# A change to a kernel

A Trainium2 kernel in raw Bass. Each change is traced through the code before it is run; then its result is given, and at the end why.

## The inputs

From the reference program:

~~~python
D_MODEL = 1024
BATCH = 1
SEQ = 512
DEPTH = 2
HEAD_DIM = 64
N_A_LAYERS = DEPTH // 2
N_B_LAYERS = DEPTH - N_A_LAYERS
MAIN_W = (3 * D_MODEL) // 4
DIFF_HEADS = MAIN_W // (2 * HEAD_DIM)
DIFF_W = DIFF_HEADS * 2 * HEAD_DIM
SB_HEADS = MAIN_W // HEAD_DIM
SB_W = SB_HEADS * HEAD_DIM
MEM_HEADS = 4
MEM_LEN = 256
MEM_W = D_MODEL - MAIN_W
MEM_HEAD_DIM = MEM_W // MEM_HEADS
MIX_W = DIFF_W + MEM_W
A_IN = 3 * DIFF_W + MEM_W + MIX_W
B_IN = SB_W + MEM_W + MIX_W
ROPE_DIM = HEAD_DIM // 4
ROPE_THETA = 500000.0
BLOCK = 128
EPS = 1e-6
CHUNK = 64
GM_WIDTH = 1024
GM_GROUPS = 4
GM_BLOCK = 128
MLA_HEADS = 8
MLA_NOPE = 128
MLA_ROPE = 64
MLA_VDIM = 128
MLA_QK_DIM = MLA_NOPE + MLA_ROPE
MLA_Q_RANK = 384
MLA_KV_RANK = 256
MLA_WIDTH = MLA_HEADS * MLA_VDIM
ROPE_THETA_2 = 10000.0
Q_BLOCK = 128
LRU_WIDTH = 1280
LRU_BLOCKS = 16
LRU_BW = LRU_WIDTH // LRU_BLOCKS
LRU_C = 8.0
CONV_W = 4
N_IN = sum(IN_SIZES)
_drawn_inputs = setup_inputs
def setup_inputs(seed=0):
    out = dict(first_inputs(seed))
    for name, value in second_inputs(seed + 1).items():
        if name != "x":
            out[name + "_2"] = value
    return out
def setup_inputs(seed=0):
    import zlib
    import numpy as np
    out = dict(_drawn_inputs(seed))
    spreads = {}
    factors = {'a_q_norm': 4.754,
     'a_k_norm': 4.111,
     'a_lambda_q1': 3.3,
     'a_lambda_k2': 8.0,
     'a_subln': 3.773,
     'kv_norm': 5.679,
     'b_norm': 5.498,
     'mem_norm': 8.0,
     'mem_q_norm': 8.0,
     'mem_k_norm': 8.0,
     'gm_ln_g_2': 40.288,
     'gm_ln_b_2': 42.424,
     'gm_bs_2': 36.8,
     'mla_q_norm_g_2': 23.371,
     'mla_kv_norm_g_2': 22.996,
     'lru_b_a_2': 64.0,
     'lru_b_x_2': 64.0,
     'post_norm_g_2': 23.032,
     'lru_conv_w_2': 4.9,
     'lru_conv_b_2': 8.0,
     'lru_w_a_2': 8.0,
     'lru_w_x_2': 8.0,
     'lru_lambda_2': 8.0,
     'w_proj_c_2': 4.444}
    for name, (base, spread) in spreads.items():
        noise = np.random.default_rng([zlib.crc32(name.encode()), seed]).standard_normal(out[name].shape)
        drawn = base * np.exp(spread * noise) if base else spread * noise
        out[name] = __import__('jax').numpy.asarray(drawn.astype(out[name].dtype))
    for name, factor in factors.items():
        out[name] = (out[name] * factor).astype(out[name].dtype)
    return out
~~~

## The kernel

This version passes the check below. Parts that the changes do not touch are left out, as marked.

~~~python
import math
import numpy as np
import concourse.bass as bass
from concourse import mybir
FP32 = mybir.dt.float32
FP32R = mybir.dt.float32r
INT32 = mybir.dt.int32
BF16 = mybir.dt.bfloat16
ACT = mybir.ActivationFunctionType
ALU = mybir.AluOpType
AX_X = mybir.AxisListType.X
P = 128
SEQ, DM = 512, 1024
KT = DM // P
TB = SEQ // P
HD = 64
MAIN = 768
MT = MAIN // P
DH = 6
SH = 12
MEM = 256
MH = 4
LAYERS = 2
LH = 8
QR, KVR = 3, 2
# ... lines 26 to 36 left out
    at, k = 8 * (t // 5), t % 5
# ... lines 38 to 44 left out
def names(prefix, n):
    return [f"{prefix}{i}" for i in range(n)]
# ... lines 47 to 53 stand in the diff
    out, at = [], 0
    for d in range(KT):
        out.append(f"{s}.merge{d}")
# ... lines 57 to 72 left out
def beside_latent():
    gate = lambda t: [(2, None)] * 3 + [(2, ("zb", t))]
# ... lines 75 to 81 left out
    at, out = 0, {}
# ... lines 83 to 96 left out
class Signals:
# ... lines 98 to 101 left out
    def sem(self, kind):
        if kind not in self.sems:
            self.sems[kind] = self.nc.alloc_semaphore(f"{self.section}_{kind}")
            self.counts[kind] = 0
        return self.sems[kind]
    def mark(self, kind, *keys):
        sem = self.sem(kind)
        self.counts[kind] += 1
        for key in keys:
            self.plan[key, self.section] = (kind, self.counts[kind])
        return sem, 1
    def after(self, *key):
        if not self.rehearsed:
            return self.sem("rehearsal"), 1
        kind, count = self.rehearsed[key, self.section]
        return self.sem(kind), count
# ... lines 118 to 122 left out
        self.signals, self.part = signals, part
    def named(self, key):
        return key if key[0] in self.COUNTED else (self.part, *key)
    def mark(self, kind, *keys):
        return self.signals.mark(kind, *[self.named(k) for k in keys])
    def after(self, *key):
        return self.signals.after(*self.named(key))
def build(nc, stream, x_in, mem_in, pos_in, const_in, tables_in, first_in, layer_in, rows_in, ws_in, out, plans):
    base = -(-nc.sbuf_base // 64) * 64
    cursor = [0]
    def place(name, at, shape, dt=FP32):
# ... lines 134 to 137 left out
        at = cursor[0]
# ... lines 139 to 151 left out
    sq = sb("sq", [P, 2, SEQ])
# ... lines 153 to 161 left out
    raw = sb("raw", [P, 2, SEQ])
    nrm = sb("nrm", [P, 2, SEQ])
    rot = sb("rot", [P, 2, SEQ])
    gate = sb("gate", [P, 2, SEQ])
# ... lines 166 to 169 left out
    km, vm = place("km", at_1, [P, 2, 2, MEM]), place("vm", at_1 + 1024, [P, 2, 2, MEM])
    qm, yf1 = place("qm", at_1 + 2048, [P, 2, SEQ]), place("yf1", at_1 + 3072, [P, KT, SEQ])
    memraw, mem_inv = place("memraw", at_1 + 7168, [P, KT, MEM]), place("mem_inv", at_1 + 10496, [P, MEM])
    mh = place("mh", at_1 + 3072, [P, KT, 2, MEM], FP32R)
# ... lines 174 to 176 left out
    q1, k1 = place("q1", at_y, [P, MT, SEQ]), place("k1", at_y + 3072, [P, MT, SEQ])
    v1 = place("v1", at_y + 6144, [P, TB, MAIN])
# ... lines 179 to 198 left out
    proj = [bank("proj0"), bank("proj1")]
# ... lines 200 to 204 left out
    def c(name, n=P):
        return const[:, CONST_COLS[name]:CONST_COLS[name] + n]
# ... lines 207 to 226 left out
    first = Part(signals, "first")
# ... lines 228 to 260 left out
            self.end = n
    def unit_of(kind, t, e):
# ... lines 263 to 272 stand in the diff
                    f(*steps[z + d])
            if 0 <= z < len(steps):
                now(steps[z - 1] if z else None, *steps[z])
            for f, d, of in after:
                if 0 <= z - d < len(steps):
                    kind, _, t, e, i = steps[z - d]
                    if kind == of and i == TB - 1 and e == len(tiles_of(kind)[t]) - 1:
                        f(kind, t)
    def keys(kind, i):
        return MEM if kind == "mem" else P * (i + 1)
    def maps(kind):
        return 2 if kind == "diff" else 1
# ... lines 285 to 288 left out
    def b_gate(t):
        return yf2[:, t, :] if t < 6 else qk[0][t - 6][:, :]
# ... lines 291 to 296 left out
        at = (SEQ if kind == "mem" else SEQ - P) * kb
# ... lines 298 to 305 left out
        at = SEQ - wide
# ... lines 307 to 326 left out
            self.n = dict.fromkeys(("job", "sq", "norm", "turn", "head", "step", "map", "unit", "tile", "gate"), 0)
        def next(self, what):
            self.n[what] += 1
            return self.n[what] - 1
    def sp_program(sp):
# ... lines 332 to 340 left out
        sp.dma_start(gate[:, 0, 0:3 * P], const_in[:, N_KEPT:N_CONST]).then_inc(late_consts, 16)
# ... lines 342 to 359 left out
    def pe_program(pe):
# ... lines 361 to 396 left out
        def job_units(S, C, W, pairs, cols=SEQ, at=None, n=0):
            j = C.next("job")
            at = (j % 2 if n < 2 else n) if at is None else at
            bank_ = proj[at] if at < 2 else lru_bank(j, n)
# ... lines 401 to 403 left out
            for i, (name, lhsT, rhs, key) in enumerate(pairs):
                W.need(name)
                if key is not None:
                    pe.wait_ge(*S.after(*key))
# ... lines 408 to 414 left out
        def job(S, C, W, pairs, cols=SEQ, n=0):
# ... lines 416 to 423 left out
        def full(S, C, W, name, src, key, cols=SEQ, release_=True):
            s = W.slot(name)
            job(S, C, W, [(name, s(k * P, k * P + P), both(src, k, 0, cols), key(k) if key else None)
                          for k in range(KT)], cols)
            if release_:
                W.finish(name)
        def tokens(S, C, W, slots, src, key, width, blocks, first_tile=0, reads=False, places=None):
            j0 = C.n["job"]
            per = SLOT // width
            for n, name in enumerate(slots):
                s = W.slot(name)
                W.need(name)
                for b in range(blocks):
                    if n == 0 and places:
                        pe.wait_ge(*S.after("read", last_at.get(places[b], j0 - 1)))
                        last_at[places[b]] = j0 + b
                    elif n == 0:
                        hold(S, j0 + b, b)
                    o = (token_bank(j0 + b, b) if not places else lru_bank(0, places[b]))[:, 0:width]
                    for k in range(per):
                        tile = first_tile + n * per + k
                        if b == 0 and key:
                            pe.wait_ge(*S.after(*key(tile)))
                        begun, ins = products(o, both(src, tile, b * P, b * P + P), s(k * width, k * width + width),
                                              n == 0 and k == 0, n == len(slots) - 1 and k == per - 1)
                        if b == k == 0:
                            release(W, begun)
                    if n == len(slots) - 1:
                        ins.then_inc(*S.mark("projected", ("job", C.next("job"))))
                        plans["released", j0 + b] = W.gone
# ... lines 454 to 465 stand in the diff
                hold(S, j0 + b, b)
                begun = term(b, 0, 0, 0, True)
                term(b, 0, 1, 0)
# ... lines 469 to 479 stand in the diff
                    if k == KT - 1:
                        release(W, begun)
# ... lines 482 to 491 stand in the diff
            m = C.next("norm")
            if m:
                pe.wait_ge(*S.after("sums_used", m - 1))
            if between:
                between(0)
            for i in range(n):
                if between and i + 1 < n:
                    between(i + 1)
                t = C.next("sq")
                pe.wait_ge(*S.after("sq", t))
                ins = mm(stat[:, 0:cols], weights, sq[:, t % 2, 0:cols], i == 0, i == n - 1)
                ins.then_inc(*S.mark("summed", ("sq_used", t), ("sums", m)))
        def added_squares(S, C, tag, between):
# ... lines 505 to 512 left out
            for i in (t - 1, t):
                pe.wait_ge(*S.after("sq", i))
                mm(stat[:, :], c("ones"), sq[:, i % 2, :], False, i == t)\
                    .then_inc(*S.mark("summed", ("sq_used", i), *([("sums", m)] if i == t else [])))
        def turn(S, C, swap, n):
            m = C.next("turn")
            pe.wait_ge(*S.after("nrm", n))
            if m:
                pe.wait_ge(*S.after("turned_used", m - 1))
            mm(turned[:, :], swap, nrm[:, n % 2, :], True, True).then_inc(*S.mark("turned", ("turned", m)))
        def heads(S, C, W, jobs, rotate, cols=SEQ, together=None, between=None):
            n0 = C.n["head"]
            C.n["head"] += len(jobs)
            def rotated(i):
                if 0 <= i < rotate:
                    turn(S, C, c("swap_a"), n0 + i)
            def summed():
                squares(S, C, c("heads"), 1, cols)
            if together:
                together()
                pe.wait_ge(late_consts, 16 * N_LATE)
                summed()
# ... lines 535 to 549 stand in the diff
                if i == len(jobs) and between:
                    between()
                if i:
                    summed()
        def attention(S, C, parts, after=(), gates=None, begin=None):
            kinds = list(parts)
# ... lines 556 to 558 left out
            if C.n["turn"]:
                pe.wait_ge(*S.after("turned_used", C.n["turn"] - 1))
# ... lines 561 to 583 left out
            def now(previous, kind, z, t, e, i):
# ... lines 585 to 588 left out
                src = prob2[:, s % 4, :] if kind == "mla" else prob1[:, 2 * (s % 4) + (kind == "stick"), :]
# ... lines 590 to 619 left out
            def tile_done(kind, t):
                if late and late[0][1] == t and late[0][0] == kind:
# ... lines 622 to 628 stand in the diff
        W = Stream()
        W.enter(FIRST, 0)
# ... lines 631 to 635 left out
        ins.then_inc(*S.mark("summed", ("sums", m)))
        def memory_squares(a, z):
            for k in range(a, z):
                pe.wait_ge(*S.after("mem_sq", k))
# ... lines 640 to 666 stand in the diff
                tokens(S, C, W, names("b.v", 4), h, hkey, 512, TB, reads=True)
                hkey = lambda k: ("h", "b", k)
                heads(S, C, W, [lambda n=n: full(S, C, W, n, h, hkey) for n in names("b.qm", 2)], 0,
                      between=lambda: full(S, C, W, "b.q0", h, hkey))
# ... lines 671 to 673 left out
            pe.wait_ge(*S.after("values_ready", s))
            gates = gate_jobs(S, C, W, names(s + ".gate", KT))
# ... lines 676 to 689 left out
            def memory_values():
                tokens(S, C, W, names("mem0.v", 2), mh, None, MEM, 2, places=(0, 5))
                pe.wait_ge(*S.after("vm", 0, 1))
                pe.wait_ge(*S.after("heads_ready", "m0"))
            def last_queries():
# ... lines 695 to 699 left out
                pe.wait_ge(*S.after("vm", 1, 1))
# ... lines 701 to 704 left out
            else:
                attention(S, C, {"stick": (stick_ops, lambda t, e, kb: v1[:, kb, t * P + HD * e:t * P + HD * e + HD]),
                                 "mem": mem_part}, gates=gates, begin=last_queries)
            for _ in range(2):
                next(gates)
            def outs(d):
# ... lines 711 to 716 stand in the diff
            m = C.next("norm")
            pe.wait_ge(*S.after("sums_used", m - 1))
            C.n["sq"] += n
            pe.wait_ge(*S.after("added", tag))
            mm(stat[:, :], c("ones"), src, True, True).then_inc(*S.mark("summed", ("sums", m)))
        for l in range(LAYERS):
            S = layers[l]
            W.enter(LAYER, NF + l * NL)
            hkey = lambda k: ("h", k)
# ... lines 726 to 736 left out
            def up_units(b0, n, first_in_, at=None, place=0):
# ... lines 738 to 745 left out
                else:
                    W.finish_at(W.at[f"up{r}"])
            def up(b0, n, first_in_, at=None, place=0):
                for _ in up_units(b0, n, first_in_, at, place):
# ... lines 750 to 763 stand in the diff
                up(22, QR, 0, place=4)
                up(22 + QR, QR, 0, at=0)
                up(28, KVR, QR, place=5)
                up(28 + KVR, KVR, QR, place=7)
# ... lines 768 to 783 left out
            pe.wait_ge(*S.after("values_ready"))
# ... lines 785 to 790 left out
            attention(S, C, {"mla": (mla_ops, lambda t, e, kb: v2[:, kb, (2 * t + e) * P:(2 * t + e) * P + P])},
                      gates=beside_units(), begin=second_pair)
# ... lines 793 to 827 left out
            def lru_gates(half):
                def block(k):
# ... lines 830 to 837 left out
                for g in range(2):
                    jobs = []
                    for k in range(4):
# ... lines 841 to 844 left out
                        begun, _ = products(jobs[k][1], w, both(y, t0 + k, 0, SEQ), True, False)
# ... lines 846 to 858 left out
                jobs = [opened(8), opened(9)]
                def across(pairs, start, stop):
                    for n, (g, k) in pairs:
                        w = block(12 + n)
                        for term, (u, v) in enumerate(TERMS):
                            for low in range(2):
                                rows_ = slice(HD * low, HD * low + HD)
                                j, bank_ = jobs[(g + low) % 2]
# ... lines 867 to 875 left out
                                elif (n, term) == (pairs[-1][0], 2):
                                    ins.then_inc(*S.mark("rows_summed", ("rows_summed", half)))
# ... lines 878 to 881 left out
                pe.wait_ge(*S.after("rows_summed", half))
# ... lines 883 to 914 left out
    def act_program(act):
        loaded = [None]
# ... lines 917 to 921 left out
        def feed(upto):
            for p in range(fed[0], min(upto, SLOTS)):
                act.wait_ge(*slot_arrival(p))
                if p >= RING:
                    act.wait_ge(slots_used, p + 1 - RING)
                for a in (0, SLOT // 2):
                    nc.scalar.activation(upper[:, p % RING, a:a + SLOT // 2], slot_source(p)[:, a:a + SLOT // 2], ACT.Copy)\
                        .then_inc(split_upper, 1)
                fed[0] = p + 1
        wanted = [0]
        def next_job(S, C, later=False):
            j = C.next("job")
            wanted[0] = plans.get(("released", j + 1 if later == "gate" else j), 0) + RING
            if not later:
                feed(wanted[0])
# ... lines 937 to 949 stand in the diff
                    act.wait_ge(*S.after("sq_used", t - 2))
                if key is not None:
                    act.wait_ge(*S.after(*key))
                nc.scalar.activation(sq[:, t % 2, 0:cols], src, ACT.Square).then_inc(*S.mark("squared", ("sq", t)))
            if jobs:
                feed(wanted[0])
            root(S, C, scale, cols, alone=cols == SEQ)
        def root(S, C, scale, cols=SEQ, half=0, alone=False):
            root_begun(S, C, scale, cols, half, alone)
            root_ended(S, C, cols)
        def root_begun(S, C, scale, cols=SEQ, half=0, alone=False):
# ... lines 961 to 967 left out
            if not alone:
                if m > half:
                    act.wait_ge(*S.after("half_var_used", m - 1 - half))
                nc.scalar.activation(half_var[:, half * cols:half * cols + cols], stat[:, 0:cols], ACT.Identity,
                                     bias=small[:, 1:2], scale=-0.5 * scale).then_inc(*S.mark("rooted", ("sums_used", m)))
        def root_ended(S, C, cols=SEQ, square=None):
# ... lines 974 to 977 left out
            if square is not None:
                act.wait_ge(*S.after("std", m))
                nc.scalar.activation(square, std[:, m % 2, 0:cols], ACT.Square).then_inc(*S.mark("rooted", ("std_sq", m)))
# ... lines 981 to 987 stand in the diff
                        act.wait_ge(*S.after("raw_used", k - 2))
                    nc.scalar.activation(raw[:, k % 2, 0:cols], bank_[:, 0:cols], ACT.Copy)\
                        .then_inc(*S.mark("raw_copied", ("raw", k)))
                    if t >= 2:
                        act.wait_ge(*S.after("sq_used", t - 2))
                    nc.scalar.activation(sq[:, t % 2, 0:cols], bank_[:, 0:cols], ACT.Square)\
                        .then_inc(*S.mark("squared", ("sq", t), ("read", j)))
                if i == n and between:
                    between()
                if i:
                    root(S, C, 1.0 / HD, cols, half=int(cols == MEM and i == 2))
        def take(S, C, dst, func=ACT.Copy, cols=SEQ, keys_=(), waits=(), block=0, bank_=None, used=True, later=False, **more):
            j = next_job(S, C, later)
            if func != ACT.Copy:
                loaded[0] = None
            act.wait_ge(*S.after("job", j))
            for key in waits:
                act.wait_ge(*S.after(*key))
            src = token_bank(j, block) if bank_ is None else bank_
            nc.scalar.activation(dst, src[:, 0:cols], func, **more)\
                .then_inc(*S.mark("taken", *([("read", j)] if used else []), *keys_))
        def take_gate(S, C, func, block=0):
# ... lines 1010 to 1016 stand in the diff
                return prob2[:, s % 4, :] if kind == "mla" else prob1[:, 2 * (s % 4) + m, :]
            def free(s):
# ... lines 1019 to 1028 left out
            def exps(kind, z, t, e, i):
# ... lines 1030 to 1032 left out
                for m in range(maps(kind)):
                    b = at.map[kind] + z * maps(kind) + m
                    act.wait_ge(*S.after("max", b))
                    nc.scalar.activation(prob(kind, s, m)[:, 0:n], scores4[b % 4][:, 0:n], ACT.Exp,
                                         bias=small[:, 16 + b % 4:17 + b % 4],
                                         scale=(P + HD) ** -0.5 if kind == "mla" else HD ** -0.5,
                                         accum_out=small[:, 20 + b % 4:21 + b % 4])\
                        .then_inc(*S.mark("exps", ("exp", b), ("score_used", b)))
            def now(previous, kind, z, t, e, i):
# ... lines 1042 to 1050 left out
                nk = keys(kind, i) // P
                dst = pt_blocks(kind, u, i, nk)
# ... lines 1053 to 1058 stand in the diff
            if kinds[0] in ("stick", "mla"):
                act.wait_ge(*S.after("std_used", C.n["norm"] - 1))
            run(kinds, [(breaks, 3, kind) if kind == "stick" else (exps, 2, kind) for kind in kinds], now,
                list(after) or [(lambda kind, t: None, 1, kinds[0])], begin)
            C.n["unit"], C.n["map"] = at.end["unit"], at.end["map"]
# ... lines 1064 to 1069 stand in the diff
        tables()
        for k in range(KT):
            if k % 2 == 0:
                act.wait_ge(x_loaded[k // 2], 16)
            nc.scalar.activation(x_sq[:, k, :], x[:, k, :], ACT.Square).then_inc(*S.mark("squared", ("x_sq", k)))
        feed(2)
        root(S, C, 1.0 / DM, alone=True)
        feed(RING)
# ... lines 1078 to 1085 stand in the diff
        for l, s in enumerate("ab"):
            if s == "a":
                heads(S, C, 2 * MT + 2, together=True)
                act.wait_ge(*S.after("mem_sums"))
                nc.scalar.activation(mem_inv[:, :], mix[:, 0:MEM], ACT.Ln, bias=small[:, 0:1], scale=1.0 / DM)\
                    .then_inc(*S.mark("rooted", ("mem_ln",)))
                act.wait_ge(*S.after("mem_ln"))
# ... lines 1093 to 1105 stand in the diff
                nc.scalar.activation(small[:, 10:12], ptp[:, 0:2], ACT.Exp).then_inc(*S.mark("lam_exps", ("lam_exps",)))
                heads(S, C, 2, MEM)
# ... lines 1108 to 1112 left out
            def mix_square(kind, t):
                k = C.next("sq")
                act.wait_ge(*S.after("mix", t))
                if k >= 2:
                    act.wait_ge(*S.after("sq_used", k - 2))
                nc.scalar.activation(sq[:, k % 2, :], mix[:, :], ACT.Square)\
                    .then_inc(*S.mark("squared", ("sq", k)))
# ... lines 1120 to 1126 left out
            def silu(t):
                loaded[0] = None
                act.wait_ge(*S.after("raw_gate", s, t))
                nc.scalar.activation(yf1[:, t, :], yf1[:, t, :], ACT.Silu).then_inc(*S.mark("taken", ("silu", s, t)))
            def last_queries():
                take(S, C, q1[:, MT - 1, :], bank_=proj[0], keys_=[("q_last", s)])
            if s == "a":
                tables()
                attention(S, C, ["diff", "mem"], [(mix_square, 1, "diff"), (lambda kind, t: root_begun(S, C, 1.0 / P), 2, "diff"),
                                                  (lambda kind, t: root_ended(S, C, square=yf1[:, KT - 1, :]), 3, "diff")],
                          raw_gate, begin=lambda: memory_values(0, (proj[0], mix)))
# ... lines 1138 to 1141 left out
            loaded[0] = None
            take(S, C, yf1[:, KT - 1, :], ACT.Silu, keys_=[("silu", s, KT - 1)], bank_=proj[0], later=True)
            for t in range(1 if s == "a" else MT, MT + 1):
                silu(t)
# ... lines 1146 to 1152 stand in the diff
            tables()
            plans["squares_at", (l, "c")] = C.n["sq"]
            for n in range(QR + KVR):
                k = QR + n if n < KVR else n - KVR
                j, t = next_job(S, C), C.next("sq")
                bank_ = token_bank(j, n if n < 4 else 0)
# ... lines 1159 to 1161 left out
                if t >= 2:
                    act.wait_ge(*S.after("sq_used", t - 2))
                nc.scalar.activation(sq[:, t % 2, :], bank_[:, :], ACT.Square)\
                    .then_inc(*S.mark("squared", ("sq", t), ("read", j)))
            root(S, C, 1.0 / (P * KVR), alone=True)
            head0 = C.n["head"]
            def take_head():
                k = C.next("head")
                take(S, C, nrm[:, k % 2, :], keys_=[("nrm", k)], waits=[("nrm_used", k - 2)] if k >= head0 + 2 else [])
# ... lines 1171 to 1181 left out
            for hd in range(2):
                take(S, C, kn(hd)[:, :], keys_=[("qk", 0)])
            def second_pair():
                take(S, C, qn(2)[:, :], bank_=ptp)
                take(S, C, qn(3)[:, :], bank_=proj[0])
# ... lines 1187 to 1192 stand in the diff
                    old = [("score", map0 + 23)] if t >= 6 else []
# ... lines 1194 to 1210 stand in the diff
                    next_job(S, C)
            act.wait_ge(*S.after("unit", C.n["unit"] - 1))
            act.wait_ge(*S.after("mix_used", 2 * MT + 4 + (LH // 2) * (l + 1) - 1))
# ... lines 1214 to 1227 left out
            for d in range(KT):
                take(S, C, raw[:, d % 2, :], keys_=[("u", d)], waits=[("u_used", d - 2)] if d >= 2 else [])
# ... lines 1230 to 1235 left out
            nc.scalar.activation(lam8[:, 0, :], lam8[:, 0, :], ACT.Exp, scale=-1.0).then_inc(*S.mark("rates", ("rate1",)))
# ... lines 1237 to 1239 left out
            for t in range(LT):
                take(S, C, xpad[:, t % 2, 3:3 + SEQ], keys_=[("xraw", t)],
                     waits=[("xraw_used", t - 2)] if t >= 2 else [("u_used", KT - 1)])
            act.wait_ge(*S.after("rates"))
            act.wait_ge(*S.after("std_used", C.n["norm"] - 1))
            for half in range(2):
                t0 = 5 * half
                for n in range(10):
                    t = t0 + (n % 4 if n < 8 else 4)
                    bank_ = lru_bank(C.n["job"], n)
                    if n in (0, 1, 2, 3, 8):
                        take(S, C, state[:, t, :], ACT.Sigmoid, keys_=[("r", t)], bias=lc(l, "b_a", t), bank_=bank_)
                    else:
                        take(S, C, ig[:, t % 4, :], ACT.Sigmoid, keys_=[("ig", t)],
                             waits=[("gx", t - 4)] if t >= 4 else [], bias=lc(l, "b_x", t), bank_=bank_)
            tables()
            ahead = C.n["job"]
# ... lines 1257 to 1266 left out
            for t in range(LT):
                loaded[0] = None
                act.wait_ge(*S.after("rest", t))
# ... lines 1270 to 1275 left out
            for t in range(LT):
                take(S, C, sq[:, t % 2, :], ACT.Silu, keys_=[("z_gate", t)], waits=[("z_gate_used", t - 2)] if t >= 2 else [])
# ... lines 1278 to 1281 left out
            for d in range(KT):
# ... lines 1283 to 1286 left out
                if t >= 2 and d >= 2:
                    act.wait_ge(*S.after("sq_used", t - 2))
                nc.scalar.activation(sq[:, t % 2, :], proj[j % 2][:, :], ACT.Square)\
                    .then_inc(*S.mark("squared", ("sq", t), ("read", j)))
# ... lines 1291 to 1294 left out
            for d in range(SUMMED):
                act.wait_ge(*S.after("x_sum", d))
                nc.scalar.activation(x[:, d, :], sum_bank(d), ACT.Copy).then_inc(*S.mark("taken", ("x", d)))
    def dve_program(dve):
        chain = [0]
        def link(S, ins, *keys_):
            chain[0] += 1
            ins.then_inc(*S.mark("vector", ("v", chain[0]), *keys_))
            dve.wait_ge(*S.after("v", chain[0]))
        step = link
        def inverse(S, C, cols=SEQ, half=0, alone=None, into=None):
# ... lines 1306 to 1325 left out
        def norm_in(S, C, dst, src, gain, tag, inv=None, cols=SEQ, keep=None, free=None, aside=lambda k: None, own=False):
# ... lines 1327 to 1361 left out
        def heads(S, C, dsts, gains, rotated, ready, cols=SEQ):
            for _ in head_units(S, C, dsts, gains, rotated, ready, cols):
                pass
        def head_units(S, C, dsts, gains, rotated, ready, cols=SEQ):
            n0 = C.n["head"]
# ... lines 1367 to 1378 left out
        def attention(S, C, finish, aside=lambda kind, z: None, gates=None):
            kinds = list(finish)
            scores4, ptps = beside if gates else apart
            at = Bases(C, kinds)
            def scale(kind):
# ... lines 1384 to 1386 left out
            def sticks(kind, z, t, e, i):
                s, b, n = at.step[kind] + z, at.map[kind] + z, keys(kind, i)
                rest, beta = prob(kind, s, 0), prob(kind, s, 1)
# ... lines 1390 to 1419 left out
            def now(previous, kind, z, t, e, i):
# ... lines 1421 to 1424 left out
            ahead = []
# ... lines 1426 to 1434 left out
        def gated(S, dst, tile, *key, of=mix):
            dve.wait_ge(*S.after("mix", tile))
            dve.wait_ge(*S.after("silu", *key))
            link(S, nc.vector.tensor_tensor(dst, of[:, :], dst, ALU.mult), ("mix_used", tile))
        def gated_pair(S, t, tile):
            dve.wait_ge(*S.after("mix", tile))
            for e in range(2):
                dve.wait_ge(*S.after("silu", "b", 2 * t + e))
                link(S, nc.vector.tensor_tensor(yf2[:, 2 * t + e, :], mix_of("mla", t, e)[:, :], b_gate(2 * t + e), ALU.mult),
                     *([("mix_used", tile)] if e else []))
        S, C = first, Counts()
# ... lines 1446 to 1462 left out
        def remainder(w, k):
# ... lines 1464 to 1466 left out
            link(S, nc.vector.scalar_tensor_tensor(out=r, in0=k, scalar=-c2, in1=r, op0=ALU.mult, op1=ALU.add))
            yield
# ... lines 1469 to 1475 stand in the diff
            link(S, nc.vector.tensor_tensor(x_sq[:, 2 * i + 1, :], x_sq[:, 2 * i + 1, :], x_sq[:, 2 * i, :], ALU.add),
                 ("x_pair", i))
        for _ in remainder(0, turns(0, 0.25)):
            pass
# ... lines 1480 to 1501 stand in the diff
            if s == "a":
                heads(S, C, [q1[:, t, :] for t in range(MT)] + [k1[:, t, :] for t in range(MT)] + [qm[:, t, :] for t in range(2)],
# ... lines 1504 to 1524 left out
                link(S, nc.vector.memset(small[:, 11:12], 1.0))
                for _ in memory(0):
                    pass
# ... lines 1528 to 1534 stand in the diff
                last = C.n["job"] - 1
                norm_in(S, C, h, x, lambda k: fc("b_norm", k), ("b",), inv,
                        free=lambda k: ("tiles_read", k // 2) if k < KT - 2 else ("job", last))
                heads(S, C, [qm[:, t, :] for t in range(2)], [fc("mem_q", l)] * 2, 0, [("heads_ready", s)] * 2)
# ... lines 1539 to 1569 left out
                                      "mem": lambda t, tile: None}, split_main, by_gate)
            for k in range(MT if s == "a" else 0):
                dve.wait_ge(*S.after("silu", s, k))
                link(S, nc.vector.tensor_tensor(tmp[:, :], k1[:, k, :], yf1[:, k, :], ALU.mult))
                split(S, y[:, k, :, :], tmp[:, :], ("y", s, k))
            gated(S, yf1[:, MT, :], at.tile["mem"], s, MT)
            split(S, y[:, MT, :, :], yf1[:, MT, :], ("y", s, MT))
            gated(S, yf1[:, MT + 1, :], at.tile["mem"] + 1, s, MT + 1, of=stat)
# ... lines 1578 to 1592 stand in the diff
            S = layers[l]
            norm_in(S, C, h, x, lambda k: lc(l, "pre", k), (), inv, own=True)
# ... lines 1595 to 1597 left out
            def add_latent(tag, acc, a, n):
                for t in range(sq0 + a + 1, sq0 + a + n):
                    two = t == sq0 + a + 1
                    dve.wait_ge(*S.after("sq", t))
# ... lines 1602 to 1630 left out
            attention(S, C, {"mla": lambda t, tile: gated_pair(S, t, tile)}, early, gates=lambda kind, t: None)
            for k in range(5, KT):
                split_b(k)
            def out_and_merge(s):
                for d in range(KT):
                    C.next("job")
                    g, j = C.next("gate"), C.next("job")
                    dve.wait_ge(*S.after("gate", g))
# ... lines 1639 to 1665 left out
            for d in range(KT):
# ... lines 1667 to 1675 left out
                dve.wait_ge(*S.after("gate", g))
# ... lines 1677 to 1686 left out
            for t in range(LT):
                C.next("job")
                dve.wait_ge(*S.after("xraw", t))
                src, dst = xpad[:, t % 2, :], tmp[:, :]
# ... lines 1691 to 1708 left out
                step(S, nc.vector.tensor_scalar(m, m, 0.0, None, ALU.max), ("rest", t))
# ... lines 1710 to 1739 left out
    with nc.Block() as block:
        @block.sync
        def _(sp):
            sp_program(sp)
        @block.gpsimd
        def _(pool):
            pool_program(pool)
        @block.tensor
        def _(pe):
            pe_program(pe)
        @block.scalar
        def _(act):
            act_program(act)
        @block.vector
        def _(dve):
# ... lines 1755 to 1842 left out
        for half in range(2):
# ... lines 1844 to 1892 left out
    for _ in range(2):
# ... lines 1894 to 1898 left out
~~~

## The check

Each version is built for the chip and then run in the instruction-level simulator with its race detector on. The run must end, and the outputs must be finite and agree with the reference within bounds. A version can fail by a data race, a semaphore race, a deadlock, NaN or inf, wrong values, a read of memory that it has not written, or a refusal by the build. The simulator fills memory that was never written with NaN and refuses most reads of bytes that still belong to an earlier tile.

## Change 1, to the kernel above

~~~diff
--- before.py
+++ after.py
@@ -47,7 +47,7 @@
 def first_stream():
     mem = lambda l: names(f"mem{l}.k", 2) + names(f"mem{l}.v", 2)
     out = names("a.q", MT) + names("a.k", MT) + names("a.qm", 2) + names("a.v", 6) + mem(0)
-    out += names("a.gate", KT) + names("a.out", KT) + mem(1)
+    out += names("a.gate", KT) + names("a.out", 4) + ["mem1.k0", "a.out4", "mem1.k1"] + names("a.out", KT)[5:] + mem(1)[2:]
     out += names("b.k", MT) + ["b.v4", "b.v5"] + names("b.v", 4) + names("b.qm", 2) + names("b.q", MT)
     return out + names("b.gate", KT) + names("b.out", KT)
 def branch_out(s, blocks):
@@ -263,10 +263,10 @@
         return t * len(tiles_of(kind)[0]) + e
     def lead(kind):
         return 3
-    def run(kinds, ahead, now, after, begin=None):
+    def run(kinds, ahead, now, after, begin=None, at=0):
         steps = [step for kind in kinds for step in steps_of(kind)]
         for z in range(-max(d for _, d, _ in ahead), len(steps) + max(d for _, d, _ in after)):
-            if z == 0 and begin:
+            if begin and z == at:
                 begin()
             for f, d, kind in ahead:
                 if 0 <= z + d < len(steps) and steps[z + d][0] == kind:
@@ -454,12 +454,12 @@
                     elif reads and b == blocks - 1:
                         ins.then_inc(*S.mark("tiles_read", ("tiles_read", n)))
                 W.finish(name)
-        def group(S, C, W, slots, src, key, behind=0):
+        def group(S, C, W, slots, src, key, joins=(0, 0, 0, 0)):
             j0 = C.n["job"]
-            ahead = len(slots) - behind
+            ahead = [b for b in range(len(slots)) if joins[b] == 0]
             def term(b, k, w, v, start=False, stop=False):
                 return mm(token_bank(j0 + b, b)[:, :], W.slot(slots[b])(k * P, k * P + P)[w], src[:, k, v, :], start, stop)
-            for b in range(ahead):
+            for b in ahead:
                 W.need(slots[b])
                 if b == 0:
                     pe.wait_ge(*S.after(*(("h_upper", *key(0)[1:-1]) if key(0)[0] == "h" else key(0))))
@@ -469,11 +469,13 @@
                 if b == 0:
                     release(W, begun)
             pe.wait_ge(*S.after(*key(0)))
-            for b in range(ahead):
+            for b in ahead:
                 term(b, 0, 0, 1)
             for k in range(1, KT):
                 pe.wait_ge(*S.after(*key(k)))
-                for b in range(len(slots) if k > 1 else ahead):
+                for b in range(len(slots)):
+                    if joins[b] >= k:
+                        continue
                     begun = term(b, k, 0, 0)
                     term(b, k, 0, 1)
                     ins = term(b, k, 1, 0, stop=k == KT - 1)
@@ -482,10 +484,12 @@
                         ins.then_inc(*S.mark("projected", ("job", C.next("job"))))
                         plans["released", j0 + b] = W.gone
                         W.finish(slots[b])
-                for b in range(ahead, len(slots) if k == 1 else ahead):
+                for b in range(len(slots)):
+                    if joins[b] != k:
+                        continue
                     W.need(slots[b])
                     hold(S, j0 + b, b)
-                    for q in range(2):
+                    for q in range(k + 1):
                         for w, v in TERMS:
                             term(b, q, w, v, q == 0 and (w, v) == TERMS[0])
         def squares(S, C, weights, n, cols=SEQ, between=None):
@@ -535,15 +539,16 @@
                 memory_squares(0, KT // 2)
                 summed()
                 memory_squares(KT // 2, KT)
+                jobs[4]()
+                rotated(0)
                 summed()
-                rotated(0)
-                jobs[4]()
-                summed()
-                rotated(1)
-                jobs[5]()
-                rotated(2)
-                summed()
-            for i in range(6 if together else 0, len(jobs) + 1):
+                for i in range(5, len(jobs) + 2):
+                    if i < len(jobs):
+                        jobs[i]()
+                    rotated(i - 4)
+                    summed()
+                return
+            for i in range(len(jobs) + 1):
                 if i < len(jobs):
                     jobs[i]()
                 rotated(i - 3)
@@ -622,7 +627,7 @@
                     mixing()
                 C.next("tile")
             run(kinds, [(scores, lead(kind), kind) for kind in kinds], now,
-                [(tile_done, 1, kind) for kind in kinds] + list(after), begin)
+                [(tile_done, 1, kind) for kind in kinds] + list(after), begin, -1 if maps(kinds[0]) == 2 else 0)
             C.n["unit"] = at.end["unit"]
             pe.wait_ge(*S.after("score_used", C.n["map"] - 1))
         S, C = first, Counts()
@@ -640,27 +645,29 @@
                 ins = mm(mix[:, 0:MEM], c("ones"), mem_sq[:, k, :], k == 0, k == KT - 1)
             if z == KT:
                 ins.then_inc(*S.mark("summed", ("mem_sums",)))
-        def memory(l):
-            hkey = lambda k: ("h", f"mem{l}", k)
-            heads(S, C, W, [lambda i=i: full(S, C, W, f"mem{l}.k{i}", mh, hkey, MEM) for i in range(2)], 0, MEM,
-                  between=(lambda: tokens(S, C, W, names("mem1.v", 2), mh, hkey, MEM, 2)) if l else None)
+        mem_key = lambda l: lambda k: ("h", f"mem{l}", k)
+        def memory_keys(l, i):
+            full(S, C, W, f"mem{l}.k{i}", mh, mem_key(l), MEM)
         for l, s in enumerate("ab"):
             t_ = "a" if s == "a" else "kv"
             hkey = lambda k, t_=t_: ("h", t_, k)
             if s == "a":
                 heads(S, C, W, [lambda n=n: full(S, C, W, n, h, hkey)
                                 for n in names("a.q", MT) + names("a.k", MT) + names("a.qm", 2)], 2 * MT,
-                      together=lambda: group(S, C, W, names("a.q", 4), h, hkey, 1))
+                      together=lambda: group(S, C, W, names("a.q", 4), h, hkey, (0, 0, 0, 1)))
                 tokens(S, C, W, names("a.v", 4), h, hkey, 512, TB)
                 tokens(S, C, W, ["a.v4", "a.v5"], h, hkey, 256, TB)
                 pe.wait_ge(*S.after("lam_rows"))
                 nc.tensor.matmul(ptp[:, 0:2], c("ones")[0:HD, :], small[0:HD, 8:10], start=True, stop=True)\
                     .then_inc(*S.mark("lam_summed", ("lam_summed",)))
-                memory(0)
+                heads(S, C, W, [lambda i=i: memory_keys(0, i) for i in range(2)], 0, MEM)
                 pe.wait_ge(*S.after("lam_exps"))
             else:
-                memory(1)
-                group(S, C, W, names("b.k", 4), h, hkey, 1)
+                C.n["head"] += 2
+                tokens(S, C, W, names("mem1.v", 2), mh, mem_key(1), MEM, 2)
+                squares(S, C, c("heads"), 1, MEM)
+                group(S, C, W, names("b.k", 4), h, hkey, (0, 0, 1, 3))
+                squares(S, C, c("heads"), 1, MEM)
                 for n in names("b.k", MT)[4:]:
                     full(S, C, W, n, h, hkey)
                 tokens(S, C, W, ["b.v4", "b.v5"], h, hkey, 256, TB)
@@ -711,6 +718,8 @@
                 if d == 0:
                     group(S, C, W, names(f"{s}.out", 4), y, lambda k: ("y", s, k))
                 elif d >= 4:
+                    if s == "a" and d < 6:
+                        memory_keys(1, d - 4)
                     full(S, C, W, f"{s}.out{d}", y, None)
             added_squares(S, C, s, outs)
         def latent_sum(tag, n, src):
@@ -750,14 +759,14 @@
                     pass
             pe.wait_ge(*S.after("c", QR - 1))
             n0 = C.n["head"]
-            for t in range(LH // 2 + 1):
-                if t < LH // 2:
-                    up(QR * t, QR, 0)
-                    C.next("head")
-                if t:
-                    turn(S, C, c("swap_b"), n0 + t - 1)
+            for t in range(LH // 2):
+                up(QR * t, QR, 0)
+                C.next("head")
+                if t > 1:
+                    turn(S, C, c("swap_b"), n0 + t - 2)
             for e in range(2):
                 up(12 + QR * e, QR, 0)
+                turn(S, C, c("swap_b"), n0 + LH // 2 - 2 + e)
             for e in range(2):
                 up(18 + KVR * e, KVR, QR)
             def second_pair():
@@ -937,13 +946,14 @@
             return j
         def feed_one():
             feed(min(fed[0] + 1, wanted[0]))
-        def squares(S, C, srcs, scale, cols=SEQ, jobs=False, tag=None):
+        def squares(S, C, srcs, scale, cols=SEQ, jobs=False, tag=None, between=lambda i: None):
             if jobs:
                 tables()
                 next_job(S, C)
                 plans["squares_at", tag] = C.n["sq"]
             for i, (src, key) in enumerate(srcs):
                 if jobs and i + 1 < len(srcs):
+                    between(i + 1)
                     next_job(S, C, i + 1 == len(srcs) - 1)
                 t = C.next("sq")
                 if t >= 2:
@@ -981,7 +991,7 @@
         def heads(S, C, n, cols=SEQ, together=False, between=None):
             for i in range(n + 1):
                 if i < n:
-                    j, k, t = next_job(S, C, between is not None and cols == MEM), C.next("head"), C.next("sq")
+                    j, k, t = next_job(S, C), C.next("head"), C.next("sq")
                     bank_ = token_bank(j, i if together and i < 4 else 0)
                     act.wait_ge(*S.after("job", j))
                     if k >= 2:
@@ -1010,7 +1020,7 @@
             g = C.next("gate")
             take(S, C, gate[:, g % 2, :], func, keys_=[("gate", g)], block=block,
                  waits=[("gate_used", g - 2)] if g >= 2 else [])
-        def attention(S, C, kinds, after=(), gates=None, begin=None):
+        def attention(S, C, kinds, after=(), gates=None, begin=None, behind=lambda: None):
             scores4, ptps = beside
             at = Bases(C, kinds)
             def prob(kind, s, m):
@@ -1053,6 +1063,7 @@
                 nc.scalar.activation(dst, ptps[s % 2][:, 0:nk * P].rearrange("p (k q) -> p k q", k=nk), ACT.Copy)\
                     .then_inc(*S.mark("pt_copied", ("pt", s)))
                 feed_one()
+                behind()
             u0 = C.n["unit"]
             if u0:
                 act.wait_ge(*S.after("unit", u0 - 1))
@@ -1064,6 +1075,13 @@
         S, C = first, Counts()
         act.wait_ge(consts_loaded, 16 * N_CONSTS)
         act.wait_ge(*S.after("eps"))
+        def memory_key(i):
+            k = C.next("head")
+            take(S, C, raw[:, k % 2, 0:MEM], cols=MEM, keys_=[("raw", k)], waits=[("raw_used", k - 2)])
+        def key_root(i):
+            k, t = C.n["head"] - 2 + i, C.next("sq")
+            act.wait_ge(*S.after("sq_used", t - 2))
+            nc.scalar.activation(sq[:, t % 2, 0:MEM], raw[:, k % 2, 0:MEM], ACT.Square).then_inc(*S.mark("squared", ("sq", t)))
         def memory_values(l, banks):
             for b in range(2):
                 take(S, C, vm[:, l, b, :], cols=MEM, keys_=[("vm", l, b)], block=b, bank_=banks and banks[b])
@@ -1078,8 +1096,9 @@
         act.wait_ge(mem_loaded, 16)
         for k in range(KT):
             nc.scalar.activation(mem_sq[:, k, :], memraw[:, k, :], ACT.Square).then_inc(*S.mark("squared", ("mem_sq", k)))
-        act.wait_ge(*S.after("angles"))
+        act.wait_ge(*S.after("angles", 0))
         nc.scalar.activation(rot[:, 0, :], rot[:, 0, :], ACT.Sin).then_inc(*S.mark("sines", ("cos",)))
+        act.wait_ge(*S.after("angles", 1))
         nc.scalar.activation(rot[:, 1, :], rot[:, 1, :], ACT.Sin).then_inc(*S.mark("sines", ("sin",)))
         loaded[0] = None
         tables()
@@ -1093,13 +1112,20 @@
                 nc.scalar.activation(mem_inv[:, :], mem_inv[:, :], ACT.Exp, scale=-0.5)\
                     .then_inc(*S.mark("rooted", ("mem_root",)))
             else:
-                heads(S, C, 2, MEM, between=lambda: (feed(wanted[0]), memory_values(1, None)))
+                key_root(0)
+                key_root(1)
+                for b in range(2):
+                    take(S, C, vm[:, 1, b, :], cols=MEM, keys_=[("vm", 1, b)], block=b, later=True)
+                feed(wanted[0])
+                root(S, C, 1.0 / HD, MEM, half=0)
                 for t in range(MT):
                     take(S, C, k1[:, t, :], block=t if t < 4 else 0, later=t >= 4)
                     feed(wanted[0])
+                    if t == 3:
+                        root(S, C, 1.0 / HD, MEM, half=1)
             for a, z in ((0, 512), (512, 768)) if s == "a" else ((512, 768), (0, 512)):
                 for b in range(TB):
-                    take(S, C, v1[:, b, a:z], cols=z - a, keys_=[("values_ready", s)], block=b, later=s == "b")
+                    take(S, C, v1[:, b, a:z], cols=z - a, keys_=[("values_ready", s)], block=b, later=s == "b" and z - a == 256)
                 feed(wanted[0])
             if s == "a":
                 act.wait_ge(*S.after("lam_summed"))
@@ -1146,7 +1172,8 @@
             if s == "a":
                 act.wait_ge(*S.after("unit", C.n["unit"] - 1))
                 act.dma_start(memraw[:, :, :], mem_in).then_inc(mem_loaded, 16)
-            squares(S, C, [(x[:, k, :], ("x", s, k)) for k in range(KT)], 1.0 / DM, jobs=True, tag=(first.part, s))
+            squares(S, C, [(x[:, k, :], ("x", s, k)) for k in range(KT)], 1.0 / DM, jobs=True, tag=(first.part, s),
+                    between=lambda i: memory_key(i) if s == "a" and i in (4, 5) else None)
         act.dma_start(rot[:, :, :], tables_in).then_inc(cols_loaded, 16)
         for l in range(LAYERS):
             S, loaded[0] = layers[l], None
@@ -1187,6 +1214,14 @@
                 take(S, C, kn(2)[:, :], bank_=mix)
                 take(S, C, kn(3)[:, :], bank_=stat, keys_=[("qk", 1)])
             map0 = C.n["map"]
+            silus = []
+            def pair_of_silus():
+                for t in silus:
+                    loaded[0] = None
+                    act.wait_ge(*S.after("b_raw", t))
+                    for k in (t - 1, t):
+                        nc.scalar.activation(b_gate(k), b_gate(k), ACT.Silu).then_inc(*S.mark("taken", ("silu", "b", k)))
+                silus.clear()
             def latent_beside(kind, item):
                 what, t = item
                 if what == "zb":
@@ -1194,17 +1229,17 @@
                     if t % 2 == 0:
                         take(S, C, b_gate(t), bank_=proj[0], later=True, keys_=[("b_raw", t)], waits=old)
                         return
-                    take(S, C, b_gate(t), ACT.Silu, bank_=proj[0], later=True, keys_=[("silu", "b", t)], waits=old)
-                    act.wait_ge(*S.after("b_raw", t - 1))
-                    nc.scalar.activation(b_gate(t - 1), b_gate(t - 1), ACT.Silu).then_inc(*S.mark("taken", ("silu", "b", t - 1)))
+                    take(S, C, b_gate(t), bank_=proj[0], later=True, keys_=[("b_raw", t)], waits=old)
+                    silus.append(t)
                     return
                 old = ("score", map0 + 8 * (t // 2) - 9)
                 if what == "q":
                     take(S, C, qn(t)[:, :], bank_=proj[0], later=True, waits=[old])
                 else:
                     take(S, C, kn(t)[:, :], bank_=proj[0], later=True, waits=[old], keys_=[("qk", t // 2)])
-            attention(S, C, ["mla"], gates=latent_beside, begin=second_pair)
+            attention(S, C, ["mla"], gates=latent_beside, begin=second_pair, behind=pair_of_silus)
             latent_beside("mla", BESIDE_LATENT[-1][1])
+            pair_of_silus()
             def out_and_merge():
                 for d in range(KT):
                     take_gate(S, C, ACT.Sigmoid)
@@ -1469,7 +1504,7 @@
             link(S, nc.vector.scalar_tensor_tensor(out=r, in0=k, scalar=-c3, in1=r, op0=ALU.mult, op1=ALU.add))
             if w == 0:
                 link(S, nc.vector.tensor_scalar(r, r, math.pi / 2, None, ALU.add))
-            link(S, nc.vector.tensor_scalar(r, r, 3.1415925, -3.1415925, ALU.min, ALU.max), ("angles",))
+            link(S, nc.vector.tensor_scalar(r, r, 3.1415925, -3.1415925, ALU.min, ALU.max), ("angles", w))
             yield
         def add_pair(i):
             dve.wait_ge(*S.after("x_sq", 2 * i + 1))
@@ -1480,22 +1515,23 @@
         rest = remainder(1, turns(1, 0.0))
         add_pair(2)
         add_pair(3)
-        for _ in rest:
-            pass
         for p in range(EARLY):
             dve.wait_ge(split_upper, 2 * p + 2)
             link(S, nc.vector.tensor_tensor(lower[:, p, :], slot_source(p), upper[:, p, :].bitcast(FP32), ALU.subtract),
                  ("early_lower", p))
         norm_in(S, C, h, x, lambda k: fc("a_norm", k), ("a",))
+        for _ in rest:
+            pass
         dve.wait_ge(late_consts, 16 * N_LATE)
         link(S, nc.vector.tensor_copy(masks[:, 0:P], c("ident")))
         link(S, nc.vector.tensor_copy(masks[:, P:4 * P], gate[:, 0, 0:3 * P]))
         dve.wait_ge(*S.after("sin"))
         link(S, nc.vector.tensor_scalar(rot[:, 1, :], rot[:, 1, :], c("sign", 1), None, ALU.mult))
         def memory(l):
+            jobs = C.n["job"]
             yield from head_units(S, C, [km[:, l, t, :] for t in range(2)], [fc("mem_k", l)] * 2, 0,
                                   [("heads_ready", f"m{l}")] * 2, MEM)
-            C.n["job"] += 2
+            C.n["job"] = jobs + (4 if l == 0 else 2)
         def mem_tile(l, k):
             norm_tile(S, mh[:, k, :, :], memraw[:, k, :], fc("mem_norm", 8 * l + k), mem_inv[:, :], MEM, ("h", f"mem{l}", k))
         for l, s in enumerate("ab"):
@@ -1528,7 +1564,7 @@
             else:
                 units = memory(1)
                 inv = norm_in(S, C, h, x, lambda k: fc("kv_norm", k), ("kv",), keep=gate[:, 0, :],
-                              aside=lambda k: next(units) if k in (5, 6) else None)
+                              aside=lambda k: next(units) if k == 6 else None)
                 for _ in units:
                     pass
                 C.n["job"] += MT + 2 * TB
@@ -1578,15 +1614,15 @@
             split(S, y[:, MT + 1, :, :], yf1[:, MT + 1, :], ("y", s, MT + 1))
             if s == "a":
                 dve.wait_ge(mem_loaded, 32)
-                for k in range(5):
+                for k in range(KT):
                     mem_tile(1, k)
             for k in range(KT):
+                if s == "a" and k in (4, 5):
+                    C.next("job")
                 j = C.next("job")
                 dve.wait_ge(*S.after("job", j))
                 step(S, nc.vector.tensor_tensor(x[:, k, :], x[:, k, :], token_bank(j, k if k < 4 else 0)[:, :], ALU.add),
                      ("read", j), ("x", s, k))
-                if s == "a" and k in (4, 5, 6):
-                    mem_tile(1, k + 1)
                 add_square(S, C.n["norm"], s, k - 1)
         inv = next_norm(S, C)
         for l in range(LAYERS):
~~~

### Trace

1. Hunks in order.
- first_stream: mem1.k0 and mem1.k1 move to either side of a.out4. Only weight order changes.
- run: `begin` fires at `z == at`, default 0.
- group: `behind` becomes a `joins` tuple (PE, token banks).
- PE heads: the `together` schedule has turns one job later (`turned`, `stat`).
- PE attention: `begin` at z = -1 for the two-map kind.
- PE `memory` is replaced by `memory_keys`. The mem1 keys run inside `outs`; two 256-column `squares` calls stand around the b.k group.
- - Layer up/turn order: turns 0 to 2 one job later, turn 3 two.
- ACT: `between` in squares, `memory_key`, `key_root`, changed `later` flags, split `angles`, delayed pairs of Silu.
- DVE: `rest` after norm_in, job counts, `mem_tile` grouped, one `aside` unit instead of two.

2. Stream against PE use. The order is a.out0..3, mem1.k0, a.out4, mem1.k1, a.out5..7, mem1.v0, v1. PE does the group at d=0; at d=4 `memory_keys(1, 0)` then out4; at d=5 `memory_keys(1, 1)` then out5. Then `tokens(... "mem1.v")`, then b.k. The orders agree.

3. Job numbers, with j0 the job of a.out0. PE: out0..3 = j0..j0+3, k0 = +4, out4 = +5, k1 = +6, out5..7 = +7..+9. ACT: the first `next_job` is j0; i=3 runs `between(4)`, taking +4, then `next_job` gives +5; i=4 takes +6, then +7. DVE: `if s == "a" and k in (4, 5): C.next("job")` skips +4 and +6. All three leave at j0+10. The values add 2; DVE sets `jobs + 2`, which cancels whatever head_units added. This agrees.

4. Does the interleaving lock? ACT stands at `memory_key` for +4 before squaring x3. PE begins +4 once its proj bank has been read (out0 or a later read, by DVE) and the mem1 tiles exist. DVE now makes all eight tiles before the x additions. DVE at k=2 needs sq1 and at k=3 sq2, both already issued. The feed for +5 needs PE to begin out4, so reads through j0+1, which DVE's addition of x1 marks before `add_square`. At i=4, +6 needs the ACT read of +4, already issued; +7 needs the DVE read of +5, with sq3 done. The loop drains provided the unprinted head of added_squares runs its outs without waiting for a later square. The printed tail, which takes only the last two squares directly after an accumulated part, fits that.

5. Does mem_tile overwrite live data? mh is at `at_1 + 3072` with 8·2·256 = 4096 words, exactly the range of yf1. The DVE loop follows `split(S, y[:, MT + 1, :, :], yf1...)`, so every yf1 tile has been consumed in DVE order. `mem_loaded, 32` still covers memraw. This closes.

6. raw read by `key_root`. `memory_key` writes `raw[:, k % 2, 0:MEM]` on ACT, and `key_root` reads it with no wait on ("raw", k). Is that a same-engine race? The file elsewhere waits explicitly, as for `mem_ln`. Here `act.wait_ge(*S.after("sq_used", t - 2))` refers to x6 or x7, marked by PE in `for i in (t - 1, t)` after the outs. Before that, out6 (+8) reused k1's proj bank, and +6 reused k0's; PE must wait for those reads. Each read count is the same increment as ("raw", k). So write, increment, PE wait, PE sq_used, ACT wait forms a chain. The unprinted lines of `job_units` must give that bank wait; they are what protects proj for these jobs.

7. Numbers of sq and norm. `memory_key` takes no sq, so x0..x7 stay contiguous for `squares_at`. Then two key squares take the next two on ACT, and the two PE `squares(..., 1, MEM)` take the same two. Norms: m0 (x), m0+1 (half 0), m0+2 (half 1), as PE issues them. The head count is raised by 2 on PE, by `memory_key` on ACT and by head_units on DVE; b.qm follows with 18 and 19 on all.

8. Order around b.k. PE: values, squares m0+1, group, squares m0+2. ACT: both key squares, vm takes, feed, root half 0, four k1 takes, root half 1. DVE at kv tile 6 calls `next(units)`, which needs root half 0; that depends on neither kv tile 7 nor the group. Head 1 needs the group, hence kv tile 7, and is drained after norm_in. One `next` must stop after head 0; the old call made one `next` per head in k 5 and 6, which fits. A PE stall on b.k3's slot is bounded: ACT's feed after the vm takes, behind the `release` in `tokens`, already reaches that slot.

9. group with (0, 0, 1, 3). First phase b=0,1 on k=0. At k=1: b=0,1 run, then b=2 does q=0,1. At k=2: b=0,1,2. At k=3: b=0,1,2, then b=3 does q=0..3, start only at q=0. At k=4..7 all four, stop at k=7. Each product occurs once and every key is already waited for. The tuple (0, 0, 0, 1) reproduces the old `behind=1`.

10. PE heads. Sums: one before, one after the first memory squares, one after job 4, then i=5..15 gives 11; total 14 for 14 heads. Turns: 0, then 1..11, twelve in all. Trip i=8: job 8 needs read 6; ACT head 6 needs raw_used 4 and sq_used 4. Sums through 5 were done at i=7, and turn 3 at i=7, so DVE can write nrm 4. Then turn 4 and sum 6 follow. Last: i=15 does turn 11 and sum 13; nrm 11 needs at most turn 10, done at i=14. No cycle.

11. `begin` at z=-1. PE has scores 0 and 1 out, then the mem0 values, then waits for vm. ACT does exps 0 (z=-2), exps 1 (z=-1), then its own begin at z=0 before exps 2. It needs no score 2, so vm arrives.

12. Layer turns. Up0, up1, up2 then turn0, up3 then turn1, up12 then turn2, up15 then turn3. ACT's head 2 needs nrm_used 0, from turn0, issued before the job whose bank needs that read. Head 3 needs turn1, before up15. `nrm[n % 2]` is not overwritten early.

13. Silu pairs. Both gates are stored under ("b_raw", t); the wait on the odd one covers the earlier even take on the same counter. Both keys ("silu", "b", k) are marked. The delay is to the end of the same `now`, after a pt copy that a tile's mix needs anyway. The last pair has an explicit `pair_of_silus()`.

14. angles. ("angles", 0) and ("angles", 1) are each marked and each waited for; DVE's norm_in needs the x root, which ACT issues earlier, so there is no cycle. `turns(1, 0.0)` runs before norm_in and its result is used after. Its buffer is in unprinted lines, so overlap with norm_in's scratch cannot be decided. The indexed form does not suggest shared scratch.

15. `later=False` for the 512-wide b values: the feed waits for slots that PE has released by the start of the last weight slot. All four token banks were already read by the 256-wide takes, so PE gets there.

16. No printed line gives a fault. The riskiest access is `key_root` reading raw, closed by the sq_used wait behind PE's reuse of the proj banks. Residual risk is the lifetime of the `turns` result and the yield point in head_units. A pass is expected.

Verdict before the run: it passes the check (chance of passing: 77 in 100).

### Result

The version passed the check. It also gave the right result on a Trainium2 chip.

## Why change 1 passed

A near version deadlocked:

~~~text
DeadlockException: Deadlock detected!
simulate(): machine quiescent with 45 timeline(s) still parked — deadlock:
  core 0 I-1107: parked on SemWait { wait: SyncWait { sync_type: semaphore, id: 100, ant_name: Some("split_upper"), wait_mode: sem_ge_imm, wait_value: Some(99), wait_reg: None }, receive_overhead_ns: 35 }
  core 0 I-15051: parked on SemWait { wait: SyncWait { sync_type: semaphore, id: 125, ant_name: Some("run_projected"), wait_mode: sem_ge_imm, wait_value: Some(47), wait_reg: None }, receive_overhead_ns: 8 }
[cut]
~~~

From that version to this one:

~~~diff
--- before.py
+++ after.py
@@ -1565,5 +1565,5 @@
                 units = memory(1)
                 inv = norm_in(S, C, h, x, lambda k: fc("kv_norm", k), ("kv",), keep=gate[:, 0, :],
-                              aside=lambda k: next(units) if k in (5, 6) else None)
+                              aside=lambda k: next(units) if k == 6 else None)
                 for _ in units:
                     pass
~~~

The weakest place is the order between the second memory-key norm and the b.k group. PE now runs `group(S, C, W, names("b.k", 4), h, hkey, (0, 0, 1, 3))` between the two `squares(S, C, c("heads"), 1, MEM)`. ACT issues `root(S, C, 1.0 / HD, MEM, half=1)` only after `t == 3`, the fourth b.k take. The group closes its jobs at `k == KT - 1`, so it needs kv tile 7, which DVE writes inside `norm_in`. Hence DVE may advance only the first key before that tile. `if k == 6 else None` does this, and `for _ in units` finishes the second key after `norm_in`.

The near version advanced twice, at 5 and 6. The second advance waits for half 1 while DVE still owes tile 7: DVE waits for ACT, ACT for the group, the group for DVE. The message fits. Projected jobs before b.k are 14 + 8 + 2 + 2 + 8 + 8 + 2 + 2 = 46, so `run_projected` at 47 is likely ACT waiting for b.k0. `split_upper` at 99 is the first half of slot 49, likely a consumer waiting for the feed that ACT cannot reach. The code decides the rule: an in-order engine must not wait for a result that depends on its own later instruction. In the earlier kernel `memory(1)` preceded the group on PE, so two early advances were safe.

The trace in hindsight. The forecast was right. Step 8 decided it: half 0 depends on "neither kv tile 7 nor the group", while head 1 "needs the group, hence kv tile 7, and is drained after norm_in". The near run confirms that dependence. Recounted: 10 jobs from a.out0, 4096 words of mh, 14 sums and 12 turns, heads 18 and 19 for b.qm. Left-out lines carried part of steps 4 (`added_squares`), 6 (`job_units`), 8 (where `head_units` yields) and 14 (the scratch of `turns`). The passing run settles those doubts for this version in the simulator. The chip run gave the right result, which supports it without proving every ordering.

To carry over. When a producer is moved behind another job on one engine, recheck every interleaved generator step on the consumer: it must not wait for that producer before the consumer has issued what the job itself needs.
